# A change to a kernel

A Trainium2 kernel in Tile. Each change is traced through the code before it is run; then its result is given, and at the end why.

## The inputs

From the reference program:

~~~python
D_MODEL = 1024
BATCH = 1
SEQ = 256
DEPTH = 2
HEAD_DIM = 64
SB_HEADS = 8
MOBA_HEADS = 8
SB_WIDTH = SB_HEADS * HEAD_DIM
MOBA_WIDTH = MOBA_HEADS * HEAD_DIM
SB_Q_BLOCK = 128
MOBA_BLOCK = 256
MOBA_TOPK = 3
MOBA_Q_CHUNK = 128
ROPE_THETA = 500000.0
ROPE_DIM = HEAD_DIM // 4
D_FF = -(-8 * D_MODEL // (3 * 256)) * 256
DEEPNORM_ALPHA = (2 * DEPTH) ** 0.25
DEEPNORM_BETA = (8 * DEPTH) ** -0.25
LN_EPS = 1e-5
IN_COLS = 3 * SB_WIDTH + 3 * MOBA_WIDTH + 2 * D_MODEL
kernel_name = "hybrid_stickbreaking_moba_swiglu_deepnorm"
_drawn_inputs = setup_inputs
def setup_inputs(seed: int = 0) -> dict:
    key = jax.random.key(seed)
    ks = jax.random.split(key, 12)
    nrm = lambda k, shape, s: jax.random.normal(k, shape, jnp.float32) * s
    L = DEPTH
    return {
        "x": jax.random.normal(ks[0], (BATCH, SEQ, D_MODEL), jnp.float32),
        "w_in": nrm(ks[1], (L, D_MODEL, IN_COLS), D_MODEL ** -0.5),
        "w_branch_sb": nrm(ks[2], (L, SB_WIDTH, D_MODEL), SB_WIDTH ** -0.5),
        "w_branch_moba": nrm(ks[3], (L, MOBA_WIDTH, D_MODEL), MOBA_WIDTH ** -0.5),
        "w_out": nrm(ks[4], (L, D_MODEL, D_MODEL), D_MODEL ** -0.5 * DEEPNORM_BETA),
        "ln_mix_g": 1.0 + nrm(ks[5], (L, D_MODEL), 0.02),
        "ln_mix_b": nrm(ks[6], (L, D_MODEL), 0.02),
        "w_ffn_gate": nrm(ks[7], (L, D_MODEL, D_FF), D_MODEL ** -0.5),
        "w_ffn_up": nrm(ks[8], (L, D_MODEL, D_FF), D_MODEL ** -0.5),
        "w_ffn_down": nrm(ks[9], (L, D_FF, D_MODEL), D_FF ** -0.5 * DEEPNORM_BETA),
        "ln_ffn_g": 1.0 + nrm(ks[10], (L, D_MODEL), 0.02),
        "ln_ffn_b": nrm(ks[11], (L, D_MODEL), 0.02),
    }
def setup_inputs(seed=0):
    import zlib
    import numpy as np
    out = dict(_drawn_inputs(seed))
    spreads = {}
    factors = {}
    for name, (base, spread) in spreads.items():
        noise = np.random.default_rng([zlib.crc32(name.encode()), seed]).standard_normal(out[name].shape)
        drawn = base * np.exp(spread * noise) if base else spread * noise
        out[name] = __import__('jax').numpy.asarray(drawn.astype(out[name].dtype))
    for name, factor in factors.items():
        out[name] = (out[name] * factor).astype(out[name].dtype)
    return out
~~~

## The kernel

This version passes the check below. Parts that the changes do not touch are left out, as marked.

~~~python
from contextlib import ExitStack
import concourse.bass as bass
import concourse.tile as tile
from concourse import mybir
from concourse._compat import with_exitstack
F32 = mybir.dt.float32
F32R = mybir.dt.float32r
AF = mybir.ActivationFunctionType
OP = mybir.AluOpType
AX = mybir.AxisListType
PSUM = bass.MemoryType.PSUM
P = 128
DEPTH = 2
D = 1024
S = 256
KC = D // P
DH = 64
WIDTH = 512
NPAIR = 4
D_FF = 2816
NFC = D_FF // P
ROPE = 16
THETA = 500000.0
ALPHA = (2 * DEPTH) ** 0.25
EPS = 1e-5
NEG = -1e30
GCOLS = 1024
NG_LAYER = 122
DOWN = ((0, (4, 5), (6, 7), 1, (8, 9), 2, (10, 11), 3, (12, 13), 14, 15, 16, 17, 18, 19, 20, 21),
        (0, (4, 5), (6, 7), 1, (8, 9), 2, (10, 11), 3, (12, 13), 16, (14, 15), 17, 18, 19, 20, 21))
STEPS = [[e for d in down for e in
          ([("n", d)] if isinstance(d, int) else [("b", d[1]), ("a", d[0]), ("t", d[0]), ("u", d[0])])]
         for down in DOWN]
BASE = [sum(NG_LAYER - NFC + len(x) for x in STEPS[:l]) for l in range(DEPTH + 1)]
EARLY = [*range(8), 8, 14, 9, 15, 20, 24, 21, 25, *range(10, 14), *range(16, 20), 22, 23, *range(26, 40)]
NACT = 12
NWIDE = 2
NTOK_FC = 4
class Weave:
    def __init__(self):
        self.t = self.act_t = self.dve_t = self.pool_t = 0.0
        self.sides = []
        self.busy = False
    def act(self, e, n, f, *args, **kw):
        f(*args, **kw)
        self.act_t = max(self.act_t, e) + n / 1200.0 + ACT_FIXED
        return self.act_t + HOP
    def dve(self, e, n, f, *args, **kw):
        f(*args, **kw)
        self.dve_t = max(self.dve_t, e) + n / 960.0 + DVE_FIXED
        return self.dve_t + HOP
    def pool(self, e, f, *args, **kw):
        f(*args, **kw)
        self.pool_t = max(self.pool_t, e) + 0.3
        return self.pool_t + HOP
    def add(self, gen, due=0.0, last=False):
        side = [gen, due]
        self.sides.insert(len(self.sides) if last or not self.sides else len(self.sides) - 1, side)
        return side
    def _step(self, side):
        self.busy = True
        try:
            side[1] = next(side[0])
        except StopIteration:
            self.sides.remove(side)
        self.busy = False
    def tick(self):
        if self.busy:
            return
        for side in list(self.sides):
            while side in self.sides and side[1] <= self.t:
                self._step(side)
    def start(self, gen):
        side = self.add(gen)
        if not self.busy:
            self._step(side)
        return side
    def finish(self, sides):
        left = [s for s in sides if s in self.sides]
        while left:
            side = min(left, key=lambda s: s[1])
            self._step(side)
            left = [s for s in left if s in self.sides]
class WeightStream:
    def __init__(self, nc, pool, w, total, weave, rings):
        self.nc, self.pool, self.w, self.total, self.weave = nc, pool, w, total, weave
        self.loaded, self.split = 0, NWHOLE
        self.done = -1
        self.current = 0
        self.rings = rings
        self._lay()
        self.dma_t = 1.7
        self.raw, self.parts, self.there, self.ready, self.dma = {}, {}, {}, {}, {}
    def _lay(self):
        self.place, self.after, there, c = [], [], [], 0
# ... lines 96 to 108 left out
    def _pieces(self, g):
        if kind(g) == "a":
            return [slice(0, 512)]
        n = 2 if g < 4 else 1
        c = GCOLS // n
        return [slice(i * c, (i + 1) * c) for i in range(n)]
    def load(self, upto, between=lambda g, i: None):
        while self.loaded < self.total:
# ... lines 117 to 127 left out
            t = self.pool.tile([P, GCOLS], F32, tag="raw", name=f"raw{g}", bufs=NRAW)
# ... lines 129 to 135 left out
    def by_dma(self, g):
        l, r = where(g)
        return r < NG_LAYER - NFC and r in BY_DMA[l] or self.aside(g)
    def aside(self, g):
        l, r = where(g)
        r -= NG_LAYER - NFC
        return r >= 0 and STEPS[l][r][0] == "n" and STEPS[l][r][1] in ASIDE[l]
    def put_aside(self, l, places):
        for g, parts in zip(filter(self.aside, range(BASE[l], BASE[l + 1])), places):
            self.parts[g] = parts
            self.dma[g] = self.weave.add(self.dma_line(g), self.weave.t)
    def dma_line(self, g):
        nc, weave = self.nc, self.weave
        hi, lo = self.parts[g]
        nc.gpsimd.dma_start(hi, self.w[place(g)], max_dma_last_dim=4096)
        yield weave.t + DMA_HI
        if self.aside(g):
            e = weave.pool(weave.t, nc.gpsimd.tensor_scalar, lo, hi.bitcast(F32), -1.0, None, op0=OP.mult) + 2.7
        else:
            e = weave.act(weave.t, GCOLS, nc.scalar.mul, lo, hi.bitcast(F32), -1.0)
        yield e
        nc.gpsimd.dma_start(lo, self.w[place(g)], accum_op=OP.add, max_dma_last_dim=4096)
        self.ready[g] = weave.t + DMA_LO
    def line(self):
        nc, weave = self.nc, self.weave
# ... lines 161 to 203 left out
    def piece(self, g, i, e):
        if i == 0:
            self.parts[g] = tuple(ring[:, self.place[g]:self.place[g] + GCOLS] for ring in self.rings)
        (hi, lo), t, sl = self.parts[g], self.raw[g], self._pieces(g)[i]
        n = sl.stop - sl.start
        e = self.weave.act(e, n, self.nc.scalar.copy, hi[:, sl], t[:, sl])
        self.ready[g] = self.weave.dve(e, n, self.nc.vector.tensor_sub, lo[:, sl], t[:, sl], hi[:, sl].bitcast(F32))
        if sl.stop == GCOLS:
            self.raw.pop(g)
            self.split += 1
            self.load(g + 1 + NRAW)
    def used(self, g):
        self.done = max(self.done, g)
    def take(self, g):
        self.current = max(self.current, g)
        while self.split <= g:
            self.weave._step(self.side)
        while g in self.dma and g not in self.ready:
            self.weave._step(self.dma[g])
        self.weave.t = max(self.weave.t, self.ready[g])
        return self.parts[g]
LINES = 64
RING = 10 * GCOLS + LINES
NRAW = 6
NWHOLE = 1
START = (("x00", 4.4), ("x10", 5.4), ("x01", 6.4), ("w10", 6.4), ("w11", 7.4), ("x11", 7.4), ("w20", 8.2), ("x02", 9.0),
         ("w21", 9.7), ("x12", 10.3), ("w30", 11.0), ("w31", 11.7))
BY_DMA = ((18, 23, 28, 33, 38), (18, 23, 28, 33, 38))
ASIDE = ((), ())
X_AFTER = {(2, 0): (0, 2), (2, 1): (1, 2)}
NSPLIT = 10
HOLD = (8, 5)
FINE = 4
N_WARM = 8
LEAD = 2
DMA_HI = 6.0
DMA_LO = 6.5
BACKLOG = 0.37
HOP = 0.21
ACT_FIXED = 0.08
DVE_FIXED = 0.06
MARGIN = 0.29
LATE = 1.8
def place(g):
    l, r = where(g)
    if r >= NG_LAYER - NFC:
        r = NG_LAYER - NFC + STEPS[l][r - (NG_LAYER - NFC)][1]
    return l * NG_LAYER + (EARLY[r] if r < len(EARLY) else r)
def where(g):
    l = sum(g >= b for b in BASE[1:-1])
    return l, g - BASE[l]
def kind(g):
    l, r = where(g)
    return "n" if r < NG_LAYER - NFC else STEPS[l][r - (NG_LAYER - NFC)][0]
def shift(r):
    if 8 <= r < 16 or 24 <= r < 48 or 64 <= r < 100:
        return 16
    return 0
@with_exitstack
def hybrid_trunk_kernel(ctx: ExitStack, tc: tile.TileContext, w, xT_in, x_in, ln_in,
                        ident_in, mask_in, rope_in, out):
    nc = tc.nc
    big = ctx.enter_context(tc.tile_pool(name="big", bufs=1))
    wpool = ctx.enter_context(tc.tile_pool(name="wpool", bufs=1))
    acts = ctx.enter_context(tc.tile_pool(name="acts", bufs=NACT))
    const = ctx.enter_context(tc.tile_pool(name="const", bufs=1))
    work = ctx.enter_context(tc.tile_pool(name="work", bufs=1))
    small = ctx.enter_context(tc.tile_pool(name="small", bufs=2))
    psM = ctx.enter_context(tc.tile_pool(name="psM", bufs=2, space=PSUM))
    psC = ctx.enter_context(tc.tile_pool(name="psC", bufs=2, space=PSUM))
    psB = ctx.enter_context(tc.tile_pool(name="psB", bufs=2, space=PSUM))
    ctx.enter_context(tc.manual_schedule())
    def unit(name, shape, dt=F32):
        return acts.tile(shape, dt, tag="u4", name=name)
    def pair_tiles(name, shape):
        return tuple(unit(f"{name}_{n}", shape, F32R) for n in ("hi", "lo"))
    def small_work(name, shape):
        return work.tile(shape, F32, tag="T", name=name, bufs=3)
    def wide_work(name, dt=F32):
        return work.tile([P, 2, 2, 384], dt, tag="A", name=name, bufs=NWIDE)
    def bankM(name, shape):
        return psM.tile(shape, F32, tag="M", name=name)
    def bankC(name, shape):
        held.append(weave.t)
        return psC.tile(shape, F32, tag="C", name=name)
    taken, held = [False], [0.0, 0.0]
    def turnC(n=1):
        while max(held[-2:][:n]) > weave.t:
            yield weave.t + 0.1
    def holdC(n=1):
        held[-n:] = [1e9] * n
        return range(len(held) - n, len(held))
    def freeC(own, e):
        for i in own:
            held[i] = e
    def banksB(name):
        return psB.tile([P, 2, 512], F32, tag="B", name=name)
    def turnB():
        while taken[0]:
            yield weave.t + 0.1
        taken[0] = True
    few = big.tile([P, 32], F32, name="few")
    zero, mhalf = few[:, 0:1], few[:, 1:2]
    xT_hi = big.tile([P, KC, S], F32R, name="xT_hi")
    xT_lo = big.tile([P, KC, S], F32R, name="xT_lo")
    xs = [big.tile([P, D], F32, name=f"x{t}") for t in range(2)]
    whi = big.tile([P, RING], F32R, name="whi")
    rope = big.tile([P, 2, 2, ROPE], F32, name="rope")
    wlo = big.tile([P, RING], F32R, name="wlo")
    weave = Weave()
    ws = WeightStream(nc, wpool, w, BASE[-1], weave, (whi, wlo))
    act, dve, pool = weave.act, weave.dve, weave.pool
    xT_raw = [unit(f"xT_raw{t}", [P, KC, P]) for t in range(2)]
    ident = const.tile([P, P], F32, name="ident")
    ends = const.tile([P, 384], F32, name="ends")
    mask = const.tile([P, 2, P], F32, name="mask")
    warm = small.tile([P, 1], F32, tag="nmu", name="warm")
    nc.gpsimd.memset(ends, 0.0)
    nc.gpsimd.memset(ends[:, P - 1::2 * P], 1.0)
    nc.vector.memset(zero, 0.0)
    nc.vector.memset(mhalf, -0.5)
    busy = bankC("busy", [P, P])
    for i in range(N_WARM):
        nc.tensor.matmul(busy, zero.to_broadcast([P, P]), zero.to_broadcast([P, P]), start=True, stop=True)
    def load_xT(t, ks, queue):
        queue.dma_start(xT_raw[t][:, ks, :], xT_in[:, t, ks, :])
    def split_xT(t, ks, e):
        n = (ks.stop - ks.start) * P
        hi = xT_hi[:, ks, t * P:(t + 1) * P]
        e = act(e, n, nc.scalar.copy, hi, xT_raw[t][:, ks, :])
        dve(e, n, nc.vector.tensor_sub, xT_lo[:, ks, t * P:(t + 1) * P], xT_raw[t][:, ks, :], hi.bitcast(F32))
    kcs = [slice(0, 2), slice(2, 4), slice(4, 8)]
    ws.side = weave.add(ws.line(), last=True)
    for t, k in ((0, 0), (1, 0), (0, 1), (1, 1)):
        load_xT(t, kcs[k], nc.scalar)
    nc.scalar.activation(warm, zero, AF.Sigmoid)
    def between(g, i):
        if (g, i) in X_AFTER:
            t, k = X_AFTER[g, i]
            load_xT(t, kcs[k], nc.sync)
    ws.load(4, between)
    for (kind, a, b), e in START:
        if kind == "x":
            split_xT(int(a), kcs[int(b)], e)
        else:
            ws.piece(int(a), int(b), e)
    weave.t = 4.5
    def late_loads():
        nc.sync.dma_start(ident, ident_in)
        nc.sync.dma_start(rope, rope_in)
        nc.sync.dma_start(mask, mask_in)
        yield 60.0
        for t in range(2):
            nc.sync.dma_start(xs[t], x_in[t * P:(t + 1) * P, :])
    weave.add(late_loads(), 12.0)
    def mm(o, a, b, start, stop):
        nc.tensor.matmul(o, a, b, start=start, stop=stop)
        n = 1
        for d in b.shape[1:]:
            n *= d
        weave.t += (max(n, 256) / 2400.0 + 0.002) * a.shape[0] / P
    def mm3(o, s_hi, s_lo, m_hi, m_lo, start, stop):
        mm(o, s_hi, m_hi, start, False)
        mm(o, s_hi, m_lo, False, False)
        mm(o, s_lo, m_hi, False, stop)
        weave.tick()
    def transpose(o, a):
        nc.tensor.transpose(o, a, ident)
        weave.t += 0.11
    def pe_after(e):
        weave.t = max(weave.t, e)
    def pe_done():
        return weave.t + HOP
    def split_line(hi, lo, src, n, e):
        e = act(e, n, nc.scalar.copy, hi, src)
        yield e
        return dve(e, n, nc.vector.tensor_sub, lo, src, hi.bitcast(F32))
    def split_to(hi, lo, src, n):
        return weave.start(split_line(hi, lo, src, n, pe_done()))
    def whole(o, g, t, first):
        raw = ws.raw[g].rearrange("p (k c) -> p k c", k=2)
        for k in range(2):
            nc.tensor.matmul(o, xT_raw[t][:, 2 * g + k, :], raw[:, k, :], start=first and k == 0, stop=False)
            weave.t += 4 * WIDTH / 2400.0
            weave.tick()
    def tok_major(o, g, t, first, last, k0):
        if g < NWHOLE:
            return whole(o, g, t, first)
        hi, lo = ws.take(g)
        hi = hi.rearrange("p (k c) -> p k c", k=2)
        lo = lo.rearrange("p (k c) -> p k c", k=2)
        for k in range(2):
            ts = slice(t * P, (t + 1) * P)
            mm3(o, xT_hi[:, k0 + k, ts], xT_lo[:, k0 + k, ts], hi[:, k, :], lo[:, k, :],
                first and k == 0, last and k == 1)
    def both_tokens(name, g0, put):
        acc = [banksB(f"{name}{t}")[:, 0, :] if g0 == 4 else bankM(f"{name}{t}", [P, WIDTH]) for t in range(2)]
        order = ((0, 0), (1, 0), (0, 1), (1, 1), (0, 2), (1, 2), (0, 3)) if g0 <= 4 else \
            ((0, 0), (0, 1), (0, 2), (1, 0), (1, 1), (0, 3), (1, 2))
        for t, k in order + ((1, 3),):
            tok_major(acc[t], g0 + k, t, k == 0, k == 3, 2 * k)
            if t == 1:
                ws.used(g0 + k)
            if k == 3:
                put(t, acc[t])
    def feat_major(o, g):
        hi, lo = ws.take(g)
        hi = hi.rearrange("p (k c) -> p k c", k=KC)
        lo = lo.rearrange("p (k c) -> p k c", k=KC)
        for k in range(KC):
            mm3(o, hi[:, k, :], lo[:, k, :], xT_hi[:, k, :], xT_lo[:, k, :], k == 0, k == KC - 1)
        ws.used(g)
    def token_out(o, g, t, s_hi, s_lo, first, last):
        hi, lo = ws.take(g)
        ts = slice(t * P, (t + 1) * P)
        for c0, ps in o:
            cs = slice(c0, c0 + ps.shape[-1])
            mm3(ps, s_hi[:, ts], s_lo[:, ts], hi[:, cs], lo[:, cs], first, last)
    ROWS = [slice(h * DH, (h + 1) * DH) for h in range(2)]
    def scaled_line(hi, lo, src, n, c, e):
        e = act(e, n, nc.scalar.activation, hi, src, AF.Copy, scale=c)
        yield e
        return dve(e, n, nc.vector.scalar_tensor_tensor, lo, src, c, hi.bitcast(F32), op0=OP.mult, op1=OP.subtract)
    def rope_line(name, ps, t, put):
        tmp = small_work(f"{name}_tok{t}", [P, 8, DH])
        e = act(pe_done(), WIDTH, nc.scalar.copy, tmp, ps.rearrange("p (h d) -> p h d", d=DH))
        yield e
        half = ROPE // 2
        a = small.tile([P, 8, ROPE], F32, tag="ra", name=f"{name}_ra{t}", bufs=1)
        b = small.tile([P, 8, ROPE], F32, tag="rb", name=f"{name}_rb{t}", bufs=1)
        cc = rope[:, t, 0, None, :].to_broadcast([P, 8, ROPE])
        s0 = rope[:, t, 1, None, :half].to_broadcast([P, 8, half])
        s1 = rope[:, t, 1, None, half:].to_broadcast([P, 8, half])
        mul = nc.vector.tensor_mul
        dve(e, P, mul, a, tmp[:, :, :ROPE], cc)
        dve(e, P // 2, mul, b[:, :, :half], tmp[:, :, half:ROPE], s0)
        dve(e, P // 2, mul, b[:, :, half:], tmp[:, :, :half], s1)
        e = dve(e, 2 * P, nc.vector.tensor_add, tmp[:, :, :ROPE], a, b)
        yield e + MARGIN + (LATE if name == "l0qmb" else 0.0)
        yield from turnC()
        tp = bankC(f"{name}_tp{t}", [P, NPAIR, P])
        own = holdC()
        flat = tmp.rearrange("p h d -> p (h d)")
        pe_after(e)
        for p in range(NPAIR):
            transpose(tp[:, p, :], flat[:, p * P:(p + 1) * P])
        yield pe_done()
        e = yield from put(tp, slice(t * P, (t + 1) * P), pe_done())
        freeC(own, e)
    PARTS = ((0, P), (P, 384))
    def scores(name, q, k, m, p0):
        ss = [banksB(f"{name}_s{j}") for j in range(2)]
        for j, s in enumerate(ss):
            for qs, ks in ((slice(0, P), slice(0, P)), (slice(P, S), slice(0, S))):
                for n, (a, b) in enumerate(((0, 0), (0, 1), (1, 0))):
                    for h, r in enumerate(ROWS):
                        mm(s[:, h, qs.start:qs.start + ks.stop], q[a][r, p0 + j, qs], k[b][r, p0 + j, ks],
                           n == 0, n == 2)
        e = pe_done()
        yield e
        ends_ = []
        for s in ss:
            diag = s.rearrange("p h (a c) -> p h a c", c=256)[:, :, :, :P]
            ends_.append(dve(e, 512, nc.vector.tensor_add, diag, diag,
                             mask[:, m, None, None, :].to_broadcast([P, 2, 2, P])))
        return ss, ends_
    def weighted(name, d, wts, v, oT, es, due=None):
        yield max(es) + MARGIN
        pTs = [banksB(f"{name}_pT{j}") for j in range(2)]
        pe_after(max(es))
        for pT, wt in zip(pTs, wts):
            for h in range(2):
                for c in range(3):
                    cs = slice(c * P, (c + 1) * P)
                    transpose(pT[:, h, cs], wt[:, h, cs])
        e = pe_done()
        yield e
        for j in range(2):
            parts = work.tile([P, 2, 6, P], F32R, tag="A", name=f"{name}_p{j}", bufs=NWIDE)
            e = yield from split_line(parts[:, :, ::2], parts[:, :, 1::2],
                                      pTs[j][:, :, :384].rearrange("p h (a c) -> p h a c", c=P), 768, e)
            if j == 1:
                taken[0] = False
            weave.start(product_line(f"{name}_o{j}", 2 * d + j, parts, v, oT, e, due))
    def product_line(name, p, parts, v, oT, e, due):
        yield e + MARGIN
        while due is not None and len(due) < 2:
            yield weave.t + 0.1
        yield from turnC(2)
        pe_after(e)
        os = [bankC(f"{name}{h}", [P, 2, 2, P]) for h in range(2)]
        own = holdC(2)
        for h, o in enumerate(os):
            o = o.rearrange("p a n c -> p (a n c)")
            va, vb = (x[:, 2 * p + h].rearrange("p a c -> p (a c)") for x in v)
            mm(o, va, parts[:, h, :4].rearrange("p a c -> p (a c)"), True, False)
            mm(o[:, S:], vb, parts[:, h, 4:].rearrange("p a c -> p (a c)"), False, True)
        e = pe_done()
        yield e
        if not oT:
            oT.extend(pair_tiles(name[:4] + "o", [P, NPAIR, S]))
        low = small_work(f"{name}_low", [P, 2, 2, P])
        both = small_work(f"{name}_both", [P, 2, P])
        for h, o in enumerate(os):
            e = act(e, S, nc.scalar.copy, low[:DH, h], o[DH:, :, 0, :])
        yield e
        for h, o in enumerate(os):
            dve(e, S, nc.vector.tensor_add, low[:DH, h], o[:DH, :, 1, :], low[:DH, h])
        for h, o in enumerate(os):
            e = dve(e, S, nc.vector.tensor_add, both[ROWS[h]], o[:DH, :, 0, :], low[:DH, h])
        freeC(own, e)
        yield e
        both = both.rearrange("p a c -> p (a c)")
        yield from split_line(oT[0][:, p, :], oT[1][:, p, :], both, S, e)
    def sb_line(name, d, q, q_there, ps, v, oT, done):
        k = work.tile([P, 2, 2, S], F32R, tag="sbk", name=f"{name}k")
        k = [k[:, n] for n in range(2)]
        e = yield from split_line(*k, ps, WIDTH, pe_done())
        e = max(e, q_there[0])
        yield e + MARGIN
        yield from turnB()
        pe_after(e)
        ss, es = yield from scores(name, q, k, 0, 0)
        ws_, fs = [], []
        for s, e in zip(ss, es):
            yield e
            two = wide_work(f"{name}_kb{len(ws_)}")
            keep, beta = two[:, 0], two[:, 1]
            e1 = act(e, 768, nc.scalar.activation, keep, s[:, :, :384], AF.Sigmoid, scale=-1.0)
            e2 = act(e, 768, nc.scalar.activation, beta, s[:, :, :384], AF.Sigmoid)
            e1 = weave.pool(e1, nc.gpsimd.memset, keep[:, :, P - 1::2 * P], 0.0)
            ws_.append((keep, beta))
            fs.append((e1, e2))
        done.append(name)
        es = []
        for (keep, beta), (e1, e2) in zip(ws_, fs):
            yield e1
            for h in range(2):
                back = keep[:, h, ::-1]
                dve(e1, 2 * 384, nc.vector.tensor_tensor_scan, back, back, ends[:, ::-1], 1.0, OP.mult, OP.add)
            w, nxt = (x.rearrange("p h c -> p (h c)") for x in (beta, keep))
            es.append(dve(e2, 768, nc.vector.tensor_mul, w[:, :767], w[:, :767], nxt[:, 1:]))
        yield from weighted(name, d, [beta for _, beta in ws_], v, oT, es)
    def mb_line(name, d, q, k, v, oT, before, done, scored):
        while len(before) < 2:
            yield weave.t + 0.1
        while len(scored) < d:
            yield weave.t + 0.1
        yield from turnB()
        scored.append(name)
        ss, es = yield from scores(name, q, k, 1, 2 * d)
        work_, fs = [], []
        for s, e in zip(ss, es):
            nmax = small.tile([P, 2, 2], F32, tag="nmax", name=f"{name}_nmax{len(fs)}")
            for n, (a, b) in enumerate(PARTS):
                e = dve(e, 2 * (b - a), nc.vector.tensor_reduce, nmax[:, :, n], s[:, :, a:b],
                        axis=AX.X, op=OP.max, negate=True)
            work_.append((s, nmax))
            fs.append(e)
        exs, es = [], []
        for (s, nmax), e in zip(work_, fs):
            yield e
            ssum = small.tile([P, 2, 2], F32, tag="ssum", name=f"{name}_ssum{len(es)}")
            ex = wide_work(f"{name}_e{len(es)}")[:, 0]
            for h in range(2):
                for n, (a, b) in enumerate(PARTS):
                    e = act(e, b - a + 300, nc.scalar.activation, ex[:, h, a:b], s[:, h, a:b], AF.Exp,
                            bias=nmax[:, h, n:n + 1], accum_out=ssum[:, h, n:n + 1])
            exs.append((ex, ssum))
            es.append(e)
        done.append(name)
        fs = []
        for (ex, ssum), e in zip(exs, es):
            yield e
            rec = small.tile([P, 2, 2], F32, tag="rec", name=f"{name}_rec{len(fs)}")
            e = dve(e, 32, nc.vector.reciprocal, rec, ssum)
            for n, (a, b) in enumerate(PARTS):
                e = dve(e, 2 * (b - a), nc.vector.tensor_mul, ex[:, :, a:b], ex[:, :, a:b],
                        rec[:, :, n:n + 1].to_broadcast([P, 2, b - a]))
            fs.append(e)
        yield from weighted(name, d, [ex for ex, _ in exs], v, oT, fs, scored)
    halves = [slice(h * 512, (h + 1) * 512) for h in range(2)]
    def residual(e, x, cs, ps, sum_out=None, scale=ALPHA, op=OP.add):
        return dve(e, cs.stop - cs.start, nc.vector.scalar_tensor_tensor, x[:, cs], x[:, cs], scale, ps,
                   op0=OP.mult, op1=op, accum_out=sum_out)
    def scale_shift(e, x, cols, sub, op, scale, g, b, e_scale, between=lambda: None):
        for c in cols:
            dve(e, c.stop - c.start, nc.vector.scalar_tensor_tensor, x[:, c], x[:, c], sub, g[:, c],
                op0=op, op1=OP.mult)
        between()
        for c in cols:
            e = dve(e_scale, c.stop - c.start, nc.vector.scalar_tensor_tensor, x[:, c], x[:, c], scale,
                    b[:, c], op0=OP.mult, op1=OP.add)
            yield c, e
    def norm_line(name, t, junk, gb, scale=ALPHA):
        x = xs[t]
        st = small.tile([P, 2], F32, tag="st", name=f"{name}_st{t}")
        nmu = small.tile([P, 1], F32, tag="nmu", name=f"{name}_nmu{t}")
        ve = small.tile([P, 1], F32, tag="ve", name=f"{name}_ve{t}")
# ... lines 603 to 610 left out
        ends = [e for _, e in scale_shift(e, x, halves, nmu, OP.add, ve, *gb, e2)]
# ... lines 612 to 626 left out
    def last_first(name, junk, gb):
        x = xs[0]
        st = small.tile([P, 2], F32, tag="st", name=f"{name}_st0")
        nmu = small.tile([P, 1], F32, tag="nmu", name=f"{name}_nmu0")
        ve = small.tile([P, 1], F32, tag="ve", name=f"{name}_ve0")
# ... lines 632 to 643 left out
        def rest(c):
            dve(e2, 512, nc.vector.scalar_tensor_tensor, y[:, c], y[:, c], ve, b[:, c], op0=OP.mult, op1=OP.add)
            nc.sync.dma_start(out[:P, c], y[:, c])
        return rest
    def last_second(name, banks, gb, down, first_rest):
        x = xs[1]
        st = small.tile([P, 3, 6], F32, tag="bn", name=f"{name}_bn1", bufs=1)
        mv = small.tile([P, 2], F32, tag="mv", name=f"{name}_mv1", bufs=1)
        ve = small.tile([P, 1], F32, tag="ve", name=f"{name}_ve1")
# ... lines 653 to 655 left out
        down([(0, first)])
        residual(pe_done(), x, cols[0], first, scale=1.0)
        dve(0.0, 512, nc.vector.bn_stats, st[:, 0, :], x[:, cols[0]])
        first_rest(halves[0])
        down([(512, second)], NFC - HOLD[-1], NFC - FINE, last=False)
        down([(512, second[:, :256])], NFC - FINE)
        residual(pe_done(), x, cols[1], second[:, :256], scale=1.0)
        dve(0.0, 256, nc.vector.bn_stats, st[:, 1, :], x[:, cols[1]])
        residual(pe_done(), x, cols[2], second[:, 256:], scale=1.0)
        down([(768, rest)], NFC - FINE, first=True)
        dve(pe_done(), 256, nc.vector.tensor_add, x[:, cols[2]], x[:, cols[2]], rest)
        e = dve(0.0, 256, nc.vector.bn_stats, st[:, 2, :], x[:, cols[2]])
        e = dve(e, 16, nc.vector.bn_aggr, mv, st[:, :len(cols), :])
        e2 = pool(e, nc.gpsimd.tensor_scalar, ve, mv[:, 1:2], EPS, None, op0=OP.add)
        e2 = pool(e2, nc.gpsimd.tensor_tensor, ve, ve, mhalf, op=OP.pow)
        for c, _ in scale_shift(e, x, cols, mv[:, 0:1], OP.subtract, ve, *gb, e2, lambda: first_rest(halves[1])):
            nc.sync.dma_start(out[P:, c], x[:, c])
    def v_parts(name):
        return [unit(f"{name}{t}", [P, 2 * NPAIR, 2, DH], F32R) for t in range(2)]
    def split_v(v, ps):
        split_to(v[:, :, 0, :], v[:, :, 1, :], ps.rearrange("p (h c) -> p h c", c=DH), WIDTH)
    def load_gb(l, i):
        tiles = []
        for j in range(2):
            tiles.append(unit(f"ln{l}{i}{j}", [P, D]))
        def late():
            for j, a in enumerate(tiles):
                nc.sync.dma_start(a, ln_in[4 * l + 2 * i + j].partition_broadcast(P))
        return tiles, late
    norms = []
    for l in range(DEPTH):
        G = BASE[l]
        L = f"l{l}"
        v_sb = v_parts(L + "vsb")
        q_mb = pair_tiles(f"{L}qmb", [P, NPAIR, S])
        def put_qmb(tp, ts, e):
            return scaled_line(*(q[:, :, ts] for q in q_mb), tp, WIDTH, 0.125, e)
        ropes = []
        def put_v(t, ps):
            split_v(v_sb[t], ps)
        def put_q(t, ps):
            ropes.append(weave.start(rope_line(L + "qmb", ps, t, put_qmb)))
        if l == 0:
            both_tokens(f"{L}pv", G, put_v)
            both_tokens(f"{L}pq", G + 4, put_q)
        else:
            for t in range(2):
                weave.finish(norms[:t + 1])
                pe_after(xT_ready[t])
                for j, put in enumerate((put_v, put_q)):
                    ps = bankM(f"{L}pvq{j}{t}", [P, WIDTH])
                    for i in range(4):
                        g = G + 4 * j + i
                        tok_major(ps, g, t, i == 0, i == 3, 2 * i)
                        if t == 1:
                            ws.used(g)
                    put(t, ps)
        sides, sigmoids, exps, gates, waiting = [], [], [], [], []
        o_sb, o_mb, scored = [], [], []
        def sb_pairs(d, g):
            q = work.tile([P, 2, 2, S], F32R, tag="sbq", name=f"{L}sbq{d}")
            q, there = [q[:, n] for n in range(2)], [0.0]
            def q_line(ps):
                there[0] = 1e9
                there[0] = yield from scaled_line(*q, ps, WIDTH, 0.125, pe_done())
            for n, name in enumerate("qk"):
                ps = bankM(f"{L}p{name}{d}", [P, 2, S])
                for j in range(2):
                    feat_major(ps[:, j, :], g + 2 * n + j)
                if n == 0:
                    first = weave.start(q_line(ps))
            weave.finish([first])
            sides.append(weave.start(sb_line(f"{L}sb{d}", d, q, there, ps, v_sb, o_sb, sigmoids)))
        def gate(c, g):
            if c % 2 == 0:
                gates.append(unit(f"{L}gate{c // 2}", [P, 2, 2, S]))
            ps = bankM(f"{L}pg{c}", [P, 2, S])
            for b in range(2):
                feat_major(ps[:, b, :], g + b)
            dst = gates[c // 2][:, c % 2]
            if len(exps) == 2:
                act(pe_done(), 512, nc.scalar.activation, dst, ps, AF.Sigmoid)
            else:
                act(pe_done(), 512, nc.scalar.copy, dst, ps)
                waiting.append(dst)
        sb_pairs(0, G + 8)
        sb_pairs(1, G + 12)
        k_mb = pair_tiles(f"{L}kmb", [P, NPAIR, S])
        def put_kmb(tp, ts, e):
            return split_line(*(k[:, :, ts] for k in k_mb), tp, WIDTH, e)
        both_tokens(f"{L}pk", G + 16, lambda t, ps: ropes.append(weave.start(rope_line(L + "kmb", ps, t, put_kmb))))
        v_mb = v_parts(L + "vmb")
        both_tokens(f"{L}pu", G + 20, lambda t, ps: split_v(v_mb[t], ps))
        gate(0, G + 24)
        weave.finish(ropes)
        for d in range(2):
            sides.append(weave.add(mb_line(f"{L}mb{d}", d, q_mb, k_mb, v_mb, o_mb, sigmoids, exps, scored)))
        for c in range(1, KC):
            gate(c, G + 24 + 2 * c)
        weave.finish(sides)
        for dst in waiting:
            act(0.0, 512, nc.scalar.activation, dst, dst, AF.Sigmoid)
        gb, late = load_gb(l, 0)
        m_t = [pair_tiles(f"{L}m{i}", [P, 4, S]) for i in range(2)]
        def m_parts(c):
            return m_t[c // 4][0][:, c % 4, :], m_t[c // 4][1][:, c % 4, :]
        for c in range(KC):
            g = G + 40 + c
            hi, lo = ws.take(g)
            hi = hi.rearrange("p (b k n) -> p b k n", b=2, k=4)
            lo = lo.rearrange("p (b k n) -> p b k n", b=2, k=4)
            ps = bankM(f"{L}pb{c}", [P, 2, S])
            for b, o in enumerate((o_sb, o_mb)):
                for k in range(4):
                    mm3(ps[:, b, :], hi[:, b, k, :], lo[:, b, k, :],
                        o[0][:, k, :], o[1][:, k, :], k == 0, k == 3)
            ws.used(g)
            mt = small_work(f"{L}mt{c}", [P, 2, S])
            dve(pe_done(), 512, nc.vector.tensor_mul, mt, gates[c // 2][:, c % 2], ps)
            e = dve(0.0, S, nc.vector.tensor_add, mt[:, 0, :], mt[:, 0, :], mt[:, 1, :])
            weave.add(split_line(*m_parts(c), mt[:, 0, :], S, e), e)
            if c == 3:
                late()
        norms = []
        for t in range(2):
            acc = banksB(f"{L}pw{t}")
            for c in range(KC):
                token_out([(512 * h, acc[:, h, :]) for h in range(2)], G + 48 + c, t, *m_parts(c), c == 0, c == KC - 1)
                if t == 1:
                    ws.used(G + 48 + c)
            norms.append(weave.start(norm_line(f"{L}a", t, acc, gb)))
        h_t = [pair_tiles(f"{L}h{i}", [P, 4, S]) for i in range((NFC + 3) // 4)]
        def h_parts(c):
            return h_t[c // 4][0][:, c % 4, :], h_t[c // 4][1][:, c % 4, :]
        def h_line(name, ps, j, t):
            sg = small_work(name, [P, 256])
            e = act(pe_done(), 256, nc.scalar.activation, sg, ps[:, :256], AF.Sigmoid)
            yield e
            dve(e, 256, nc.vector.tensor_mul, sg, sg, ps[:, :256])
            e = dve(e, 256, nc.vector.tensor_mul, sg, sg, ps[:, 256:])
            yield e + MARGIN
            tp = bankC(name + "T", [P, 2, P])
            pe_after(e)
            for i in range(2):
                transpose(tp[:, i, :], sg[:, i * P:(i + 1) * P])
            ts = slice(t * P, (t + 1) * P)
            e = pe_done()
            yield e
            yield from split_line(h_t[0][0][:, 2 * j:2 * j + 2, ts], h_t[0][1][:, 2 * j:2 * j + 2, ts], tp, 256, e)
# ... lines 805 to 807 left out
        def sums_line(i, e):
# ... lines 809 to 816 left out
            elif i < 4:
                both = work.tile([P, 2, 2, S], F32R, tag=("sbq", "sbk")[i - 2],
# ... lines 819 to 848 left out
        sides = []
# ... lines 850 to 870 left out
        banks = [[(512 * h, a[:, h, :]) for h in range(2)] for a in acc]
# ... lines 872 to 881 left out
        def into(o, s_hi, s_lo, m_hi, m_lo, last=False):
            mm3(o, s_hi, s_lo, m_hi, m_lo, not any(o is b for b in begun), last)
            begun.append(o)
        def chunk(part, g, c, t, first=None, last=False):
            hi, lo = ws.take(g)
            ts = slice(t * P, (t + 1) * P)
            s_hi, s_lo = h_parts(c)
            for c0, ps in part:
                cs = slice(c0, c0 + ps.shape[-1])
                if first is None:
                    into(ps, s_hi[:, ts], s_lo[:, ts], hi[:, cs], lo[:, cs])
                else:
                    mm3(ps, s_hi[:, ts], s_lo[:, ts], hi[:, cs], lo[:, cs], first, last)
# ... lines 895 to 948 left out
            def down(part, c0=NFC - HOLD[l], c1=NFC, first=False, last=True, t=t):
                for c in range(c0, c1):
                    chunk(part, g + c - NFC + HOLD[l], DOWN[l][c - NFC], t, first and c == c0, last and c == NFC - 1)
                    if t == 1:
                        ws.used(g + c - NFC + HOLD[l])
                weave.finish([combine])
# ... lines 955 to 965 left out
    def blk(wt, k0, nk, c0, n):
        return wt[k0 * P:(k0 + nk) * P, c0:c0 + n].reshape(nk, P, n).transpose(1, 0, 2)
# ... lines 968 to 973 left out
    qk = [[blk(w_in, 0, KC, c0 + p * P, P) for c0 in (0, 512)] for p in range(NPAIR)]
    k_mb, v_mb = ([blk(w_in, 2 * i, 2, c0, 512) for i in range(4)] for c0 in (2048, 2560))
# ... lines 976 to 995 left out
    mb = np.where(i[None, :] <= i[:, None], f(0), f(NEG)).astype(f)
# ... lines 997 to 999 left out
    cos, sin = np.cos(ang), np.sin(ang)
    rope = np.stack([np.concatenate([cos, cos], 1), np.concatenate([-sin, sin], 1)], axis=1)
    rope = rope.reshape(2, P, 2, ROPE).transpose(1, 0, 2, 3)
    return ident, mask, rope.astype(f)
_OUTS = [((1, S, D), "float32")]
def kernel(**inputs):
# ... lines 1006 to 1012 left out
    ident, mask, rope = _constants()
# ... lines 1014 to 1023 left out
    for name, v in named.items():
        v = _np.ascontiguousarray(v)
        arrays[f"in_{name}_dram"] = v
        args.append(nc.dram_tensor(f"in_{name}_dram", v.shape, _mybir.dt.from_np(v.dtype), kind="ExternalInput").ap())
    outs = []
    for i, (shape, dtype) in enumerate(_OUTS):
        dt = _mybir.dt.from_np(_np.dtype(dtype))
        outs.append(nc.dram_tensor(f"out_{i}_dram", shape, dt, kind="ExternalOutput").ap())
# ... lines 1032 to 1036 left out
~~~

## The check

Each version is built for the chip and then run in the instruction-level simulator with its race detector on. The run must end, and the outputs must be finite and agree with the reference within bounds. A version can fail by a data race, a semaphore race, a deadlock, NaN or inf, wrong values, a read of memory that it has not written, or a refusal by the build. The simulator fills memory that was never written with NaN and refuses most reads of bytes that still belong to an earlier tile. Tile gives a tile its slot at its first write; tiles of one tag take their slots in the order in which the code first writes them, while other ready work may be reordered; a deadlock over slots is found when the kernel is built.

## Change 1, to the kernel above

~~~diff
--- before.py
+++ after.py
@@ -5,6 +5,7 @@
 from concourse._compat import with_exitstack
 F32 = mybir.dt.float32
 F32R = mybir.dt.float32r
+BF16 = mybir.dt.bfloat16
 AF = mybir.ActivationFunctionType
 OP = mybir.AluOpType
 AX = mybir.AxisListType
@@ -32,10 +33,12 @@
           ([("n", d)] if isinstance(d, int) else [("b", d[1]), ("a", d[0]), ("t", d[0]), ("u", d[0])])]
          for down in DOWN]
 BASE = [sum(NG_LAYER - NFC + len(x) for x in STEPS[:l]) for l in range(DEPTH + 1)]
-EARLY = [*range(8), 8, 14, 9, 15, 20, 24, 21, 25, *range(10, 14), *range(16, 20), 22, 23, *range(26, 40)]
+EARLY = [*range(4), *range(16, 20), *range(4, 8), 8, 14, 9, 15, 20, 24, 21, 25, *range(10, 14), 22, 23,
+         *range(26, 40)]
 NACT = 12
 NWIDE = 2
 NTOK_FC = 4
+TURNED = DH + ROPE
 class Weave:
     def __init__(self):
         self.t = self.act_t = self.dve_t = self.pool_t = 0.0
@@ -238,6 +241,7 @@
 LEAD = 2
 DMA_HI = 6.0
 DMA_LO = 6.5
+DMA_TURN = 4.2
 BACKLOG = 0.37
 HOP = 0.21
 ACT_FIXED = 0.08
@@ -256,7 +260,7 @@
     l, r = where(g)
     return "n" if r < NG_LAYER - NFC else STEPS[l][r - (NG_LAYER - NFC)][0]
 def shift(r):
-    if 8 <= r < 16 or 24 <= r < 48 or 64 <= r < 100:
+    if 8 <= r < 48 or 64 <= r < 100:
         return 16
     return 0
 @with_exitstack
@@ -315,7 +319,8 @@
     act, dve, pool = weave.act, weave.dve, weave.pool
     xT_raw = [unit(f"xT_raw{t}", [P, KC, P]) for t in range(2)]
     ident = const.tile([P, P], F32, name="ident")
-    ends = const.tile([P, 384], F32, name="ends")
+    ends = const.tile([P, 384], BF16, name="ends")
+    turn = const.tile([P, 2, S], F32, name="turn")
     mask = const.tile([P, 2, P], F32, name="mask")
     warm = small.tile([P, 1], F32, tag="nmu", name="warm")
     nc.gpsimd.memset(ends, 0.0)
@@ -424,32 +429,42 @@
         e = act(e, n, nc.scalar.activation, hi, src, AF.Copy, scale=c)
         yield e
         return dve(e, n, nc.vector.scalar_tensor_tensor, lo, src, c, hi.bitcast(F32), op0=OP.mult, op1=OP.subtract)
-    def rope_line(name, ps, t, put):
-        tmp = small_work(f"{name}_tok{t}", [P, 8, DH])
-        e = act(pe_done(), WIDTH, nc.scalar.copy, tmp, ps.rearrange("p (h d) -> p h d", d=DH))
+    def turn_tables():
+        tab = small_work("tab", [P, 2, 2, P])
+        nc.gpsimd.memset(tab[:, 0], 1.0)
+        nc.gpsimd.memset(tab[:, 1], 0.0)
+        for n in range(2):
+            for t in range(2):
+                nc.gpsimd.tensor_copy(tab[:, n, t].rearrange("p (h d) -> p h d", d=DH)[:, :, :ROPE],
+                                      rope[:, t, n, None, :].to_broadcast([P, 2, ROPE]))
+        yield weave.t + 3.0
+        yield from turnC()
+        tp = bankC("turn_tp", [P, 2, 2, P])
+        own = holdC()
+        for n in range(2):
+            for t in range(2):
+                transpose(tp[:, n, t], tab[:, n, t])
+        e = act(pe_done(), 512, nc.scalar.copy, turn, tp.rearrange("p n t c -> p n (t c)"))
+        freeC(own, e)
+    def rope_line(name, ps, raw, dst, c, there, key):
+        other = dst[:, 0].bitcast(F32)
+        e = act(pe_done(), WIDTH, nc.scalar.activation, raw, ps, AF.Copy, scale=c)
         yield e
         half = ROPE // 2
-        a = small.tile([P, 8, ROPE], F32, tag="ra", name=f"{name}_ra{t}", bufs=1)
-        b = small.tile([P, 8, ROPE], F32, tag="rb", name=f"{name}_rb{t}", bufs=1)
-        cc = rope[:, t, 0, None, :].to_broadcast([P, 8, ROPE])
-        s0 = rope[:, t, 1, None, :half].to_broadcast([P, 8, half])
-        s1 = rope[:, t, 1, None, half:].to_broadcast([P, 8, half])
-        mul = nc.vector.tensor_mul
-        dve(e, P, mul, a, tmp[:, :, :ROPE], cc)
-        dve(e, P // 2, mul, b[:, :, :half], tmp[:, :, half:ROPE], s0)
-        dve(e, P // 2, mul, b[:, :, half:], tmp[:, :, :half], s1)
-        e = dve(e, 2 * P, nc.vector.tensor_add, tmp[:, :, :ROPE], a, b)
-        yield e + MARGIN + (LATE if name == "l0qmb" else 0.0)
+        for o, i, n in ((0, half, half), (half, 0, half), (ROPE, ROPE + half, DH - half), (TURNED - half, DH, half)):
+            nc.sync.dma_start(other[o:o + n], raw[i:i + n])
+        yield weave.t + DMA_TURN
+        e = weave.t
         yield from turnC()
-        tp = bankC(f"{name}_tp{t}", [P, NPAIR, P])
+        t2 = bankC(f"{name}_t2", [P, 2, S])
         own = holdC()
-        flat = tmp.rearrange("p h d -> p (h d)")
-        pe_after(e)
-        for p in range(NPAIR):
-            transpose(tp[:, p, :], flat[:, p * P:(p + 1) * P])
-        yield pe_done()
-        e = yield from put(tp, slice(t * P, (t + 1) * P), pe_done())
+        cos, sin = (turn[:TURNED, n, None, :].to_broadcast([TURNED, 2, S]) for n in range(2))
+        dve(e, WIDTH, nc.vector.tensor_mul, t2[:TURNED], other[:TURNED], sin)
+        dve(e, WIDTH, nc.vector.tensor_mul, raw[:TURNED], raw[:TURNED], cos)
+        e = dve(e, WIDTH, nc.vector.tensor_add, raw[:TURNED], raw[:TURNED], t2[:TURNED])
         freeC(own, e)
+        yield e
+        there[key] = yield from split_line(dst[:, 0], dst[:, 1], raw, WIDTH, e)
     PARTS = ((0, P), (P, 384))
     def scores(name, q, k, m, p0):
         ss = [banksB(f"{name}_s{j}") for j in range(2)]
@@ -544,14 +559,15 @@
             w, nxt = (x.rearrange("p h c -> p (h c)") for x in (beta, keep))
             es.append(dve(e2, 768, nc.vector.tensor_mul, w[:, :767], w[:, :767], nxt[:, 1:]))
         yield from weighted(name, d, [beta for _, beta in ws_], v, oT, es)
-    def mb_line(name, d, q, k, v, oT, before, done, scored):
-        while len(before) < 2:
+    def mb_line(name, d, q, k, there, v, oT, before, done, scored):
+        while len(before) < 2 or len(scored) < d or not {("q", d), ("k", d)} <= there.keys():
             yield weave.t + 0.1
-        while len(scored) < d:
-            yield weave.t + 0.1
+        e = max(there["q", d], there["k", d])
+        yield e + MARGIN
         yield from turnB()
         scored.append(name)
-        ss, es = yield from scores(name, q, k, 1, 2 * d)
+        pe_after(e)
+        ss, es = yield from scores(name, q, k, 1, 0)
         work_, fs = [], []
         for s, e in zip(ss, es):
             nmax = small.tile([P, 2, 2], F32, tag="nmax", name=f"{name}_nmax{len(fs)}")
@@ -686,24 +702,20 @@
     for l in range(DEPTH):
         G = BASE[l]
         L = f"l{l}"
-        v_sb = v_parts(L + "vsb")
-        q_mb = pair_tiles(f"{L}qmb", [P, NPAIR, S])
-        def put_qmb(tp, ts, e):
-            return scaled_line(*(q[:, :, ts] for q in q_mb), tp, WIDTH, 0.125, e)
-        ropes = []
+        v_sb, v_mb = v_parts(L + "vsb"), v_parts(L + "vmb")
         def put_v(t, ps):
             split_v(v_sb[t], ps)
-        def put_q(t, ps):
-            ropes.append(weave.start(rope_line(L + "qmb", ps, t, put_qmb)))
+        def put_u(t, ps):
+            split_v(v_mb[t], ps)
         if l == 0:
             both_tokens(f"{L}pv", G, put_v)
-            both_tokens(f"{L}pq", G + 4, put_q)
+            both_tokens(f"{L}pu", G + 4, put_u)
         else:
             for t in range(2):
                 weave.finish(norms[:t + 1])
                 pe_after(xT_ready[t])
-                for j, put in enumerate((put_v, put_q)):
-                    ps = bankM(f"{L}pvq{j}{t}", [P, WIDTH])
+                for j, put in enumerate((put_v, put_u)):
+                    ps = bankM(f"{L}pvu{j}{t}", [P, WIDTH])
                     for i in range(4):
                         g = G + 4 * j + i
                         tok_major(ps, g, t, i == 0, i == 3, 2 * i)
@@ -738,18 +750,32 @@
             else:
                 act(pe_done(), 512, nc.scalar.copy, dst, ps)
                 waiting.append(dst)
-        sb_pairs(0, G + 8)
-        sb_pairs(1, G + 12)
-        k_mb = pair_tiles(f"{L}kmb", [P, NPAIR, S])
-        def put_kmb(tp, ts, e):
-            return split_line(*(k[:, :, ts] for k in k_mb), tp, WIDTH, e)
-        both_tokens(f"{L}pk", G + 16, lambda t, ps: ropes.append(weave.start(rope_line(L + "kmb", ps, t, put_kmb))))
-        v_mb = v_parts(L + "vmb")
-        both_tokens(f"{L}pu", G + 20, lambda t, ps: split_v(v_mb[t], ps))
+        if l == 0:
+            weave.add(turn_tables(), weave.t)
+        qk, there = {}, {}
+        def turned(name, c, g):
+            banks = [bankM(f"{L}p{name}mb{d}", [P, 2, S]) for d in range(2)]
+            raw = unit(f"{L}{name}mb_raw", [P, 2, 2, S])
+            for i in range(4):
+                hi, lo = (x.rearrange("p (k c) -> p k c", k=2) for x in ws.take(g + i))
+                for p in range(NPAIR):
+                    ps, cs = banks[p // 2], slice(p * P, (p + 1) * P)
+                    for k in range(2):
+                        mm3(ps[:, p % 2, :], hi[:, k, cs], lo[:, k, cs], xT_hi[:, 2 * i + k, :], xT_lo[:, 2 * i + k, :],
+                            i == 0 and k == 0 and p % 2 == 0, i == 3 and k == 1 and p % 2 == 1)
+                    if i == 3 and p % 2 == 1:
+                        d = p // 2
+                        qk[name, d] = unit(f"{L}{name}mb{d}", [P, 2, 2, S], F32R)
+                        weave.start(rope_line(f"{L}{name}mb{d}", ps, raw[:, d], qk[name, d], c, there, (name, d)))
+                ws.used(g + i)
+        turned("q", 0.125, G + 8)
+        sb_pairs(0, G + 12)
+        sb_pairs(1, G + 16)
+        turned("k", 1.0, G + 20)
+        for d in range(2):
+            q, k = ([qk[name, d][:, n] for n in range(2)] for name in "qk")
+            sides.append(weave.add(mb_line(f"{L}mb{d}", d, q, k, there, v_mb, o_mb, sigmoids, exps, scored)))
         gate(0, G + 24)
-        weave.finish(ropes)
-        for d in range(2):
-            sides.append(weave.add(mb_line(f"{L}mb{d}", d, q_mb, k_mb, v_mb, o_mb, sigmoids, exps, scored)))
         for c in range(1, KC):
             gate(c, G + 24 + 2 * c)
         weave.finish(sides)
~~~

### Trace

1. The hunks, in order.
   - `BF16` is added.
   - `EARLY` is reordered, and `TURNED = 80` and `DMA_TURN` are added.
   - `shift(r)` now also returns 16 for r 16..23.
   - `ends` becomes bf16, and `turn` [P,2,256] F32 joins `const`.
   - `turn_tables` uses a T tile, a C bank and `turn`.
   - `rope_line` is rewritten: four SBUF-to-SBUF DMAs on sync, a C bank `t2`, and a split into `dst`.
   - `mb_line` waits on `there` and scores with p0 = 0.
   - `v_mb` moves to the start of the layer. `turned` uses two M banks, a `raw` unit and `qk` units (tag u4).
   - The `ra`, `rb`, `q_mb` and `k_mb` tiles and `weave.finish(ropes)` go.

2. Does every group still receive its own weights? The old places were pv 0–3, pq 4–7, sb0 8,14,9,15, sb1 20,24,21,25, pk 10–13, pu 16–19 and gate 0 22,23. The new list gives r 0–3: 0–3, r 4–7: 16–19 (pu), r 8–11: 4–7 (`turned("q", …, G + 8)`), r 12–15: 8,14,9,15, r 16–19: 20,24,21,25, r 20–23: 10–13 (`turned("k", …, G + 20)`) and r 24,25: 22,23. That is 40 entries, and each call base matches. The shift now covers the granules used as stationary operands. `_lay` is left out, so its use of the shift is not judged.

3. Accumulation in `turned`. Bank d holds p = 2d and p = 2d+1, 256 fp32 columns each, which is exactly 2 KiB. At i=0, p=0, k=0 the first matmul has start set and clears the whole bank's bits. p=1 then begins without start on other columns. The Trainium skill's PSUM page says such a matmul overwrites where the bit is clear, so p=1 begins clean. No second start occurs in the bank. In the middle, i=2 adds to both halves. At i=3, k=1, p=1 the last matmul carries stop, and only then does `rope_line` read the bank. p=2 and p=3 do the same in the other bank.

4. The rotation. `half` is 8, and the DMAs give other[0:8]=raw[8:16], other[8:16]=raw[0:8], other[16:72]=raw[24:80] and other[72:80]=raw[64:72]. Row 64 receives raw row 72, so head 1 swaps correctly too. Rows 16..63 receive finite values and meet sin = 0 and cos = 1. Rows 80..127 of `other` are unwritten; the multiply reads only `other[:TURNED]`, and the split later writes all of `dst[:, 0]`. The table `[-sin, sin]` gives x1·cos − x2·sin. Scaling by 0.125 beforehand is exact and linear.

5. Is `turn` traced before it is read? `rope` is loaded by `late_loads`, due at 12.0. The two `both_tokens` calls cost about 16 × 1.28 us from 4.5, so `late_loads` has run when `turn_tables` is added. It fires on the first tick of `turned("q")`, waits 3 us, transposes four [128,128] blocks into one 2 KiB bank and copies to `turn`. `turned` lasts about 96 × 0.109 = 10.4 us, and the first rope line multiplies more than 4 us after that loop nears its end. The write precedes the read.

6. Operand rules. `t2[:80]` is an fp32 write to PSUM from two SBUF inputs that both start at partition 0. The add has one PSUM input. The DMAs move F32 to `dst[:, 0].bitcast(F32)`, so no cast is asked of the sync queue. GpSimd touches only SBUF. In the scan, the bf16 `ends` holds 0 and 1 exactly; the vector engine converts streams to fp32, and the output stays fp32. The F32 view writes into an F32R tile, but every byte that the matmuls read is rewritten by `split_line` as F32R. A builder rule over all writers of such a tile cannot be seen.

7. Races through reused bytes. The multiply into `raw[:TURNED]` follows DMAs that read `raw`, and the split's write of `dst[:, 0]` follows the multiply that reads `other`. Both are overlaps on pool tiles, so the framework puts semaphores there. `scores` reads `qk[name, d][:, n]`, written by the split. Is it traced first? `mb_line` holds until `{("q", d), ("k", d)} <= there.keys()`, and `there[key]` is set only after the final subtraction is emitted. That replaces `weave.finish(ropes)`.

8. C banks. `turn_tables` and `rope_line` each wait on `turnC()`, then allocate, write, read and free within one step. No bank is held over a yield there, so no slot waits on a later instruction.

9. The 12 u4 slots. After `turned("k")` v_sb 2, v_mb 2, q 2, k 2, o_sb 2 and `k_raw` make 11. gate 0 makes 12, since `q_raw` has long been finished. The second gate tile, at c=2, needs `k_raw` ended. Each gate costs about 5.2 us of PE time, so c=2 writes some 15 us after `turned("k")`. The k lines need about 0.5 + 4.2 us, then six vector operations of 0.6 us and splits, some 10–11 us even behind sb1's scans. By c=4, v_sb and the first q and k tiles are finished. In the m loop nothing from `turned` survives, and that count is unchanged.

10. Do the products still get traced before the `token` stage reads `o_mb`? The sb lines begin about 10 us later than before. With about 13 us per turn of B: sb0 20–34, sb1 34–47, mb0 47–60, mb1 60–73, products by about 78. Gates end beyond 82, since side matmuls advance `weave.t`. The slack is smaller but positive.

11. Space, near the limit. In bytes: `big` 107392, raw 24576, u4 49152, `ident` and `mask` 1536, `ends` 768, `turn` 2048, T 6144, A 12288, sbk and sbq 8192: 212096. Small tiles at 32 B padding add about 512, making 212608 against about 212,800. Net growth is 2048 − 768 − 1024 = 256 B. It fits by the printed tiles; a further tag in the left-out `norm_line` or `last_first` cannot be counted.

12. Weighing. No fault is followed to an end. The riskiest new access is the DMA into `dst[:, 0]` with its later reuse as the rounded half, closed by `there[key] = yield from split_line(dst[:, 0], dst[:, 1], raw, WIDTH, e)` and the wait in `mb_line`. What remains open is a build refusal over the about 200 B left or the F32 view, and a slot deadlock at c=2. The forecast is a pass.

Verdict before the run: it passes the check (chance of passing: 80 in 100).

### Result

The version read memory that it had not written, or went out of bounds.

~~~text
RuntimeError: Attempt to read data for sbuf tensor l0mbo_hi_1424 (id: 110) accessed memory that's potentially conflicting with
  - l0kmb0_943 (line 281, id: 79)
~~~

## Trying a fix

The message reports a read of `l0mbo_hi_1424` (id 110) on bytes still owned by `l0kmb0_943` (line 281, id 79): a quarter of `o_mb` was never written. `product_line` fills quarter `p`, and the loop over `c` reads all four at `c = 0`. `weave.finish(sides)` ends `mb_line`, but the product started in `weighted` is in no list. `finish` leaves `weave.t` unchanged, so that product is still due later. The quarter k = 3 is read after seven `mm3` calls, about 2.3 us, likely too soon for its wait, matmuls, additions and split. Placing `turned("q", 0.125, G + 8)` before `sb_pairs` likely used up step 10's slack. A repair must trace every product before that read. Waiting there covers both branches; advancing time lets `turnC` and `turnB` end.

~~~diff
--- before.py
+++ after.py
@@ -291,5 +291,5 @@
         held.append(weave.t)
         return psC.tile(shape, F32, tag="C", name=name)
-    taken, held = [False], [0.0, 0.0]
+    taken, held, product_sides = [False], [0.0, 0.0], []
     def turnC(n=1):
         while max(held[-2:][:n]) > weave.t:
@@ -500,5 +500,5 @@
             if j == 1:
                 taken[0] = False
-            weave.start(product_line(f"{name}_o{j}", 2 * d + j, parts, v, oT, e, due))
+            product_sides.append(weave.start(product_line(f"{name}_o{j}", 2 * d + j, parts, v, oT, e, due)))
     def product_line(name, p, parts, v, oT, e, due):
         yield e + MARGIN
@@ -779,5 +779,7 @@
         for c in range(1, KC):
             gate(c, G + 24 + 2 * c)
-        weave.finish(sides)
+        while any(s in weave.sides for s in sides + product_sides):
+            weave.t += 0.1
+            weave.tick()
         for dst in waiting:
             act(0.0, 512, nc.scalar.activation, dst, dst, AF.Sigmoid)
~~~

Every product is now traced through its split before `o_sb` or `o_mb` is read, in both layers. At the wait, four gates, two `o_sb`, two `v_mb` and two `o_mb` tiles make 10 of 12 u4 slots, and no tile is added. The new risk is the moved clock: left-out weight lines run in the added ticks, and later work is interleaved differently, so a slot deadlock or a second late write could show. A pass is more likely. Chance of passing: 83 in 100.

The patched version passed the check.

The pass shows that the late products were the fault. `while any(s in weave.sides for s in sides + product_sides)` guards both branches and cures it; the patched version was not run on a chip. No run tested the clock steps alone. The merge matmuls can no longer be traced between the steps of the products. "never written" means not yet; "`finish` leaves `weave.t` unchanged" is false where its steps call `pe_after`. `weave.add(split_line(*m_parts(c)` still lacks a guard.

## Why change 1 failed

The rule that decides the case comes from the code and the message: a read emitted before its write cannot be ordered after it, since dependencies are drawn from accesses already traced. `weave.finish` drains just the generators passed to it, and not those that they start. `start` steps a new generator only `if not self.busy`, and `product_line` yields before its first instruction, so a product launched from within another generator's step has emitted nothing yet.

The earlier kernel had the same unguarded merge; timing alone protected it, likely helped by `weave.finish(ropes)` ahead of gates 1 to 7. On a chip the matmul would take stale bytes and give wrong values (not run).

The trace in hindsight. Step 10 asked the right question and closed it with an estimate: "products by about 78. Gates end beyond 82 … The slack is smaller but positive." The figure of 13 us per turn of B was assumed, and nothing counted the products' own waits: `while due is not None and len(due) < 2`, then `yield from turnC(2)`. More important, an estimated time was taken as a guard. The step should have asked which generators `weave.finish(sides)` drains; in the failing version `weave.start(product_line(...))` discards its handle, and the patched version keeps it.

The step also called the reader the "`token` stage"; it is the merge loop over `G + 40 + c`. Step 12 then left this thin slack out of its open risks. The slot count of step 9 and the byte sum of step 11 recount correctly.

To carry over. When a change delays side generators in a hand-scheduled kernel, check for every tile they write that a wait for those very generators, nested ones included, or for a mark that they set after the write, as `there[key]` is, precedes the first read; estimated slack in `weave.t` orders nothing.
